# A change to a kernel

A Trainium2 kernel in Tile. Each change is traced through the code before it is run; then its result is given, and at the end why.

## The inputs

From the reference program:

~~~python
D_MODEL = 1024
BATCH = 1
SEQ = 512
DEPTH = 1
CHUNK = 64
D_MIX = D_MODEL
HEAD_DIM = 64
ATT_WIDTH = 3 * D_MIX // 8
ATT_HEADS = ATT_WIDTH // HEAD_DIM
ATT_PAST_CHUNKS = 8
ATT_BAND = (ATT_PAST_CHUNKS + 1) * CHUNK
REL_CLIP = 128
ML_WIDTH = 3 * D_MIX // 8
ML_HEADS = ML_WIDTH // HEAD_DIM
CONV_WIDTH = 4
GLA_WIDTH = D_MIX - ATT_WIDTH - ML_WIDTH
GLA_HEADS = 4
GLA_DV = GLA_WIDTH // GLA_HEADS
GLA_DK = GLA_DV // 2
GLA_KW = GLA_HEADS * GLA_DK
GLA_RANK = 16
GLA_TAU = 16.0
IN_SPLITS = (ATT_WIDTH, ATT_WIDTH, ATT_WIDTH, ATT_WIDTH,
             ML_WIDTH, ML_WIDTH, ML_WIDTH, ML_WIDTH, ML_HEADS, ML_HEADS, ML_WIDTH,
             GLA_KW, GLA_KW, GLA_WIDTH, GLA_RANK, GLA_WIDTH)
D_IN = sum(IN_SPLITS)
EPS = 1e-6
NEG = -1e30
MLA_HEADS = 8
QK_NOPE_DIM = 64
QK_ROPE_DIM = 32
QK_HEAD_DIM = QK_NOPE_DIM + QK_ROPE_DIM
V_HEAD_DIM = 64
Q_LORA_RANK = 256
KV_LORA_RANK = 128
ROPE_THETA = 10000.0
Q_BLOCK = 128
MLA_OUT = MLA_HEADS * V_HEAD_DIM
RWKV_HEADS = 8
def setup_inputs(seed=0):
    out = dict(first_inputs(seed))
    for name, value in second_inputs(seed + 1).items():
        if name != "x":
            out[name + "_2"] = value
    return out
def setup_inputs(seed=0):
    import zlib
    import numpy as np
    out = dict(_drawn_inputs(seed))
    spreads = {}
    factors = {'b_alpha': 2.772,
     'rel_bias': 7.004,
     'q_norm_g_2': 3.966,
     'kv_norm_g_2': 3.301,
     'mla_out_g_2': 4.472,
     'rwkv_w2_2': 8.0,
     'rwkv_a0_2': 4.002,
     'rwkv_a2_2': 4.034,
     'rwkv_k_k_2': 8.0,
     'rwkv_k_a_2': 5.991,
     'rwkv_gn_g_2': 6.605,
     'rwkv_gn_b_2': 7.302,
     'router_b_2': 3.964,
     'exp_b1_2': 8.0,
     'exp_b2_2': 6.427,
     'ln2_g_2': 2.809,
     'ln2_b_2': 2.863}
    for name, (base, spread) in spreads.items():
        noise = np.random.default_rng([zlib.crc32(name.encode()), seed]).standard_normal(out[name].shape)
        drawn = base * np.exp(spread * noise) if base else spread * noise
        out[name] = __import__('jax').numpy.asarray(drawn.astype(out[name].dtype))
    for name, factor in factors.items():
        out[name] = (out[name] * factor).astype(out[name].dtype)
    return out
~~~

## The kernel

This version passes the check below. Parts that the changes do not touch are left out, as marked.

~~~python
import numpy as np
from contextlib import ExitStack
from types import SimpleNamespace
import concourse.bass as bass
from concourse import mybir
F32 = mybir.dt.float32
F32R = mybir.dt.float32r
I32 = mybir.dt.int32
U32 = mybir.dt.uint32
U8 = mybir.dt.uint8
AF = mybir.ActivationFunctionType
OP = mybir.AluOpType
AX = mybir.AxisListType
PSUM = bass.MemoryType.PSUM
P = 128
S = 512
NT = S // P
# ... lines 18 to 45 left out
def constants():
# ... lines 47 to 74 left out
    hs = np.zeros((P, 2), np.float32)
    hs[:64, 0] = 1.0
    hs[64:, 1] = 1.0
    c["hsel"] = hs
# ... lines 79 to 83 left out
        self.tc, self.nc, self.I, self.ctx = tc, nc, I, ctx
# ... lines 85 to 133 left out
    nc, I = k.nc, k.I
# ... lines 135 to 144 left out
    k.one = k.t(cp, [P, 1], tag="one")
# ... lines 146 to 151 left out
        ps = k.t(psp, [P, S], tag="ps")
# ... lines 153 to 155 left out
def evac_split(k, ps, hi, lo, sc=None):
# ... lines 157 to 161 left out
        nc.scalar.activation(hi, ps, AF.Identity, scale=sc)
        nc.vector.scalar_tensor_tensor(out=lo, in0=ps, scalar=sc, in1=hi.bitcast(F32), op0=OP.mult, op1=OP.subtract)
def block1(k):
    nc, I, tc = k.nc, k.I, k.tc
    st = ExitStack()
    with st:
# ... lines 168 to 176 left out
        with body:
# ... lines 178 to 217 left out
            def proj_tok_pieces(c0, n, evac):
# ... lines 219 to 223 left out
                for i, (uh, ul) in enumerate(us):
                    for t in range(NT):
                        for j in range(kc):
                            kk = i * kc + j
                            ts = slice(t * P, (t + 1) * P)
                            k.mm3(pss[t][:, :n], hh[:, kk, ts], hl[:, kk, ts], uh[:, j], ul[:, j], kk == 0, kk == KD - 1)
# ... lines 230 to 235 left out
            ap = (k.pool("att", 1, None, body), k.pool("attw", 3, None, body))
# ... lines 237 to 266 left out
        def product(ps, t, i, u):
            for j in range(2):
                kk = i * 2 + j
                ts = slice(t * P, (t + 1) * P)
                k.mm3(ps, yh[:, kk, ts], yl[:, kk, ts], u[0][:, j], u[1][:, j], kk == order[0] * 2, kk == order[-1] * 2 + 1)
        def finish(ps, t, nh):
            ns = slice(nh * S, (nh + 1) * S)
            xt = x[:, t, ns]
# ... lines 275 to 277 left out
            nc.vector.tensor_mul(xt, xt, fg[:, ns])
# ... lines 279 to 307 left out
    k.nc.scalar.activation(th, ps, AF.Tanh, scale=0.5)
    k.nc.vector.scalar_tensor_tensor(out=out, in0=th, scalar=1.0, in1=ps, op0=OP.add, op1=OP.mult)
def log_sigmoid(k, pool, out, x, n, rows, bias):
    nc = k.nc
    a = k.t(pool, [P, n], tag="ls_a", bufs=1)
    m = k.t(pool, [P, n], tag="ls_m", bufs=1)
    a, m = a[rows], m[rows]
    nc.scalar.activation(a, x, AF.Abs, bias=bias)
    nc.scalar.activation(a, a, AF.Exp, scale=-1.0)
    nc.scalar.activation(a, a, AF.Ln, bias=k.one[rows])
    nc.vector.tensor_scalar(out=m, in0=x, scalar1=bias, scalar2=0.0, op0=OP.add, op1=OP.min)
    nc.vector.tensor_sub(out, m, a)
def gla(k, proj_T, proj_tok, psp, y, ctx):
    nc, I = k.nc, k.I
    gp = k.pool("gla", 1, None, ctx)
    gw = k.pool("glaw", 2, None, ctx)
    q = k.t(gp, [P, S], tag="q")
    kt = k.t(gp, [P, S], tag="k")
    v = k.t(gp, [P, NT, 256], tag="v")
    ga = k.t(gp, [P, NT, 16], tag="ga")
    G = y[:, :, 768:1024]
    nm = I["gmask"].shape[1]
    masks = k.t(gp, [P, nm], U8, tag="masks")
    with k.tc.tile_pool(name="glam", bufs=1) as mp:
        raw = k.t(mp, [P, nm], tag="raw")
        nc.sync.dma_start(raw, I["gmask"])
        nc.vector.tensor_copy(masks, raw)
    bd = k.t(gp, [P, 256], tag="bd")
    nc.sync.dma_start(bd, I["bdiag"])
    gg = k.t(gp, [P, 256], tag="gg")
    nc.sync.dma_start(gg, I["rv"][0:1, RV["gla_g"]].to_broadcast([P, 256]))
    wa = k.t(gp, [16, P], tag="wa")
    nc.sync.dma_start(wa, I["w_alpha"])
    def ev_v(t, ps):
        nc.scalar.copy(v[:, t], ps[:, :256])
        nc.scalar.copy(ga[:, t], ps[:, 256:272])
    proj_tok(3724, 272, ev_v)
    pg = k.t(psp, [P, S], tag="ps")
    for t in range(NT):
        nc.tensor.transpose(pg[:16, t * P:(t + 1) * P], ga[:, t], k.ident)
    gaT = k.t(gp, [16, S], tag="gaT")
    nc.vector.tensor_copy(gaT, pg[:16])
    pa = k.t(psp, [P, S], tag="ps")
    nc.tensor.matmul(pa, wa, gaT, start=True, stop=True)
    la = k.t(gp, [P, S], tag="la")
    log_sigmoid(k, gw, la, pa, S, slice(0, P), k.pv[:, PV["b_alpha"]])
    nc.vector.tensor_scalar(out=la, in0=la, scalar1=1.0 / 16.0, scalar2=0.0, op0=OP.mult, op1=OP.min)
    zero = k.t(gp, [P, P], tag="zero")
    nc.vector.memset(zero, 0.0)
    b = k.t(gp, [P, S], tag="b")
    bl = k.t(gp, [P, S], tag="bl")
    def summed_from_start(b):
        for t in range(NT):
            ts = slice(t * P, (t + 1) * P)
            nc.vector.tensor_tensor_scan(out=b[:, ts], data0=la[:, ts], data1=zero, initial=0.0, op0=OP.add, op1=OP.add)
    summed_from_start(b)
    sl = LEVELS[-1]
    nc.vector.tensor_scalar_max(la, la, -140.0 / sl)
    summed_from_start(bl)
    def ev_qk(f, ps):
        if f == 0:
            nc.scalar.mul(q, ps, 32 ** -0.5)
        else:
            nc.scalar.copy(kt, ps)
    proj_T(3468, 256, ev_qk)
    def ev_g(t, ps):
        silu2(k, gw, G[:, t], ps[:, :256], 256, "gth")
        nc.vector.scalar_tensor_tensor(out=G[:, t], in0=G[:, t], scalar=0.5, in1=gg, op0=OP.mult, op1=OP.mult)
    proj_tok(3996, 256, ev_g)
    att = k.t(gp, [P, 4, NT, P], tag="att")
    nc.gpsimd.memset(att, 0.0)
    for n, s in enumerate(LEVELS + (0,)):
        X = k.t(gw, [P, S], tag="X")
        if s:
            nb = S // (2 * s)
            bv, Xv, qv, kv = (a.rearrange("p (n h s) -> p n h s", n=nb, h=2) for a in (b, X, q, kt))
            ref = bv[:, :, 0, s - 1:s].to_broadcast([P, nb, s])
            nc.vector.tensor_sub(Xv[:, :, 0], ref, bv[:, :, 0])
            nc.vector.tensor_sub(Xv[:, :, 1], bv[:, :, 1], ref)
            nc.scalar.activation(X, X, AF.Exp)
            nc.vector.tensor_mul(Xv[:, :, 0], Xv[:, :, 0], kv[:, :, 0])
            nc.vector.tensor_mul(Xv[:, :, 1], Xv[:, :, 1], qv[:, :, 1])
# ... lines 390 to 396 stand in the diff
            nc.vector.tensor_sub(vb(X), vb(bl), vb(bl)[:, :, sl // 2 - 1:sl // 2].to_broadcast([P, S // sl, sl]))
            L, R = (k.t(gw, [P, S], tag=t) for t in ("XL", "XR"))
            nc.scalar.activation(L, X, AF.Exp, scale=-1.0)
            nc.scalar.activation(R, X, AF.Exp)
            nc.vector.tensor_mul(L, L, kt)
# ... lines 402 to 417 stand in the diff
    dec = k.t(gp, [P, NT], tag="dec")
    nc.vector.tensor_copy(dec, eq.rearrange("p (n s) -> p n s", n=NT)[:, :, P - 1])
    nc.vector.tensor_mul(eq, eq, q)
    ek = k.t(gp, [P, NT, P], tag="ek")
    nc.vector.tensor_sub(ek, bend.to_broadcast([P, NT, P]), b.rearrange("p (n s) -> p n s", n=NT))
    nc.scalar.activation(ek, ek, AF.Exp)
    nc.vector.tensor_mul(ek, ek, kt.rearrange("p (n s) -> p n s", n=NT))
    pk = k.t(psp, [P, S], tag="ps")
    for t in range(NT - 1):
        nc.tensor.transpose(pk[:, t * P:(t + 1) * P], ek[:, t], k.ident)
    ekt = k.t(gp, [P, 3 * P], tag="ekt")
    nc.scalar.copy(ekt, pk[:, :3 * P])
    o = k.t(gp, [P, NT, 256], tag="o")
    state = None
    for t in range(NT):
        ts = slice(t * P, (t + 1) * P)
        po = k.t(psp, [P, S], tag="ps")
        if state is not None:
            nc.tensor.matmul(po[:, :256], eq[:, ts], state, start=True, stop=False)
        for h in range(4):
            nc.tensor.matmul(po[:, h * 64:(h + 1) * 64], att[:, h, t], v[:, t, h * 64:(h + 1) * 64],
                             start=state is None, stop=state is None or h == 3)
        nc.scalar.copy(o[:, t], po[:, :256])
        if t < NT - 1:
            pst = k.t(psp, [P, S], tag="ps")
            nc.tensor.matmul(pst[:, :256], ekt[:, ts], v[:, t], start=True, stop=True)
            new = k.t(gw, [P, 256], tag="state")
            nc.vector.tensor_mul(new, pst[:, :256], bd)
            if state is not None:
                nc.vector.scalar_tensor_tensor(out=new, in0=state, scalar=dec[:, t:t + 1], in1=new, op0=OP.mult, op1=OP.add)
            state = new
    head_norm(k, gw, o, None, G, G, 4)()
def head_norm(k, pool, num, rden, G, out, nh, gain=None):
    nc = k.nc
    nv = num if len(num.shape) == 4 else num.rearrange("p t (h d) -> p t h d", h=nh)
    ss = k.t(pool, [P, NT, nh], tag="hn_ss", bufs=1)
    sf = ss.rearrange("p t h -> p (t h)")
    for t in range(NT):
        sq = k.t(pool, [P, nh, 64], tag="hn_sq")
        nc.scalar.activation(sq, nv[:, t], AF.Square)
        nc.vector.tensor_reduce(out=ss[:, t], in_=sq, axis=AX.X, op=OP.add)
    if rden is not None:
        nc.vector.tensor_mul(sf, sf, rden)
        nc.vector.tensor_mul(sf, sf, rden)
    k.rsqrt(sf, sf, NT * nh, 1.0 / 64, EPS)
    if rden is not None:
        nc.vector.tensor_mul(sf, sf, rden)
    def apply():
        for t in range(NT):
            sq = k.t(pool, [P, nh, 64], tag="hn_sq")
            nc.vector.tensor_mul(sq, nv[:, t], ss[:, t].unsqueeze(2).to_broadcast([P, nh, 64]))
            h3 = lambda a: a.rearrange("p (h d) -> p h d", h=nh)
            if gain is None:
                nc.vector.tensor_mul(h3(out[:, t]), sq, h3(G[:, t]))
            else:
                nc.vector.tensor_mul(sq, sq, h3(gain))
                nc.vector.scalar_tensor_tensor(out=h3(out[:, t]), in0=h3(G[:, t]), scalar=1.0, in1=sq, op0=OP.add, op1=OP.mult)
    return apply
def mlstm(k, proj_T, proj_tok, psp, psb, y, mp, mw, more, step, early):
    nc, I = k.nc, k.I
    gctx = ExitStack()
    tp = k.pool("mlt", 1, None, gctx)
    gate = k.t(mp, [P, NT, 38], tag="gate")
    nc.gpsimd.memset(gate, 0.0)
    A = y[:, :, 384:768]
    v = k.t(mp, [P, NT, 6, 65], tag="v")
    nc.gpsimd.memset(v, 1.0)
    gg = k.t(mp, [P, 384], tag="gg")
    nc.scalar.dma_start(gg, I["rv"][0:1, RV["ml_g"]].to_broadcast([P, 384]))
    nsel = k.t(mp, [38, 6, P], F32R, tag="nsel")
    nc.vector.scalar_tensor_tensor(
        out=nsel, in0=k.ident[0:38, 0:6].unsqueeze(2).to_broadcast([38, 6, P]), scalar=-1.0,
        in1=k.ident[0:38, 32:38].unsqueeze(2).to_broadcast([38, 6, P]), op0=OP.mult, op1=OP.subtract)
    def ev_o(t, ps):
        nc.scalar.copy(gate[:, t, 0:6], ps[:, 384:390])
        nc.scalar.copy(gate[:, t, 32:38], ps[:, 390:396])
        nc.scalar.activation(A[:, t], ps[:, :384], AF.Tanh, scale=0.5)
    proj_tok(2688, 396, ev_o)
    pg = k.t(psb, [P, S], tag="ps")
    for t in range(NT):
# ... lines 498 to 544 left out
    def head(h):
        hs = slice((h % 2) * 64, (h % 2) * 64 + 64)
# ... lines 547 to 549 left out
        for j in range(NT):
# ... lines 551 to 556 left out
            nc.tensor.matmul(ps[:, :n], qk[hs, 3 + h // 2, j * P:(j + 1) * P], qk[hs, h // 2, j * P:], start=True, stop=True)
# ... lines 558 to 584 left out
def attention(k, proj_T, proj_tok, psp, y, ap, aw, step):
    nc, I = k.nc, k.I
# ... lines 587 to 604 left out
    def head(i, h, st):
        hs = slice((h % 2) * 64, (h % 2) * 64 + 64)
# ... lines 607 to 612 left out
        yield from softmax_pv(k, aw, psp, qk[hs, h // 2, i * P:(i + 1) * P], qk[hs, 3 + h // 2], bias[:, h],
# ... lines 614 to 616 left out
        if h == 5:
            nc.vector.reciprocal(st.sums, st.sums)
            nc.vector.tensor_mul(y[:, i, 0:384].rearrange("p (h d) -> p h d", h=6),
                                 st.po[:, :384].rearrange("p (h d) -> p h d", h=6),
                                 st.sums.unsqueeze(2).to_broadcast([P, 6, 64]))
# ... lines 622 to 633 left out
def softmax_pv(k, pool, psp, qT, kT, bias, v, out, total, i, scale):
    nc = k.nc
    L = (i + 1) * P
    ps = k.t(psp, [P, S], tag="ps")
    nc.tensor.matmul(ps[:, :L], qT, kT[:, :L], start=True, stop=True)
    s = k.t(pool, [P, S], tag="s")
    mx = k.t(pool, [P, 1], tag="mx")
    nc.vector.tensor_tensor_reduce(out=s[:, :L], in0=ps[:, :L], in1=bias[:, S - L:], scale=1.0, scalar=-3.0e38,
                                   op0=OP.add, op1=OP.max, accum_out=mx)
    nc.vector.tensor_scalar_mul(mx, mx, -scale)
    nc.scalar.activation(s[:, :L], s[:, :L], AF.Exp, bias=mx, scale=scale, accum_out=total)
# ... lines 645 to 649 left out
    nc.any.tensor_copy(pT[:, :L], pt[:, :L])
# ... lines 651 to 681 left out
def bcast(k, pool, name, tag, n=None, off=0, bufs=None):
# ... lines 683 to 685 left out
    k.nc.scalar.dma_start(t, k.I["rv"][0:1, sl.start + off:sl.start + off + n].to_broadcast([P, n]))
# ... lines 687 to 694 left out
def rope_tables(k, psp):
    nc, I = k.nc, k.I
# ... lines 697 to 699 left out
    with ExitStack() as st:
# ... lines 701 to 711 left out
        nc.vector.tensor_mul(ang, pf.unsqueeze(2).to_broadcast([P, NT, 16]), invf.unsqueeze(1).to_broadcast([P, NT, 16]))
# ... lines 713 to 724 left out
        ps = k.t(psp, [P, S], tag="ps")
# ... lines 726 to 775 left out
        ps = k.t(self.psp, [P, S], tag="ps")
# ... lines 777 to 800 left out
    row = lambda sl: k.I["rv"][0, sl].rearrange("(p c) -> p c", p=P)
# ... lines 802 to 814 left out
def mod_row(k, pool, name, tag, lo=0, n=D, bufs=None):
    t = k.t(pool, [P, n], tag=tag, bufs=bufs)
    v = MR[name]
    k.nc.scalar.dma_start(t, k.modr[v:v + 1, lo:lo + n].to_broadcast([P, n]))
# ... lines 819 to 832 left out
class Block2:
# ... lines 834 to 856 left out
    def inputs(self, t, x, pool, psp):
# ... lines 858 to 865 left out
        ts = slice(t * P, (t + 1) * P)
        for i in range(2):
# ... lines 868 to 877 left out
            else:
                b3 = lambda a: a[:, ks].unsqueeze(2).to_broadcast([P, 4, P])
                nc.vector.tensor_mul(h, p3, b3(self.sc))
                nc.vector.tensor_add(h, h, b3(self.sh))
            nc.scalar.copy(self.hh[:, ks, ts], h)
            nc.vector.tensor_sub(self.hl[:, ks, ts], h, self.hh[:, ks, ts])
# ... lines 884 to 925 left out
    def residual(self, ctx):
# ... lines 927 to 929 left out
        for nh in range(2):
            ns = slice(nh * S, (nh + 1) * S)
            eg, eb = (mod_row(k, p, n, n, nh * S, S) for n in ("emb_g", "emb_b"))
            for t in range(NT):
                ts = slice(t * P, (t + 1) * P)
                x = k.t(p, [P, S], tag="x", bufs=2)
                nc.sync.dma_start(x, self.xd[ts, ns])
                nc.gpsimd.tensor_mul(x, x, eg)
                nc.gpsimd.tensor_add(x, x, eb)
                nc.sync.dma_start(self.base[ts, ns], x)
        zero = k.t(p, [P, S], tag="x", bufs=2)
        nc.gpsimd.memset(zero, 0.0)
        for t in range(NT + 1):
            nc.sync.dma_start(self.yd[t * P:(t + 1) * P].rearrange("p (a n) -> p a n", a=2), zero.unsqueeze(1).to_broadcast([P, 2, S]))
# ... lines 944 to 977 left out
        nc, I = k.nc, k.I
# ... lines 979 to 1013 left out
        k.nc.scalar.activation(out, ps, AF.Identity, scale=self.c["om"][:, f:f + 1])
# ... lines 1015 to 1041 left out
    def feature(self, f, km, rm):
# ... lines 1043 to 1088 left out
        rb = rn.unsqueeze(2).to_broadcast([P, 8, 64])
# ... lines 1090 to 1112 left out
        ps = k.t(self.psp, [P, S], tag="ps")
# ... lines 1114 to 1116 left out
    def removal(self, q):
        k = self.k
        nc, c = k.nc, self.c
        for a in range(2):
            hs = slice(a * 64, (a + 1) * 64)
            ps = k.t(self.psp, [P, S], tag="ps")
            for t in range(NT):
                ts = slice(t * P, (t + 1) * P)
                nc.tensor.matmul(ps[:, ts], q.be[hs, ts], q.ar[hs, 0, ts], start=True, stop=True)
            nc.vector.tensor_mul(q.mb.rearrange("p (t a) n -> p t a n", a=2)[:, :, a], ps.rearrange("p (t n) -> p t n", t=NT),
                                 c["mmask"][:, 1:2].to_broadcast([P, NT, P]))
            yield
        for i in range(0, NI, 4):
            X = k.t(self.rt, [P, 4, P], tag="X", bufs=1)
            nc.vector.tensor_mul(X.rearrange("p i (b t) -> p i b t", t=16),
                                 q.mb[:, i:i + 4].rearrange("p i (b t) -> p i b t", t=16),
                                 c["dblk"].unsqueeze(1).unsqueeze(3).to_broadcast([P, 4, 8, 16]))
            nc.vector.tensor_reduce(out=q.cb[:, i:i + 4], in_=X.rearrange("p i (b t) -> p i t b", t=16), axis=AX.X, op=OP.add)
    def substitute(self, qs):
# ... lines 1136 to 1149 left out
        for j in range(1, 16):
            if j % 4 == 0:
                yield
            nc.vector.tensor_mul(tb[:, :j, :j], yb[:, :j, :j], ab[:, :j, j].unsqueeze(1).to_broadcast([P, j, j]))
# ... lines 1154 to 1157 left out
    def invert(self, f):
# ... lines 1159 to 1167 left out
        for i4 in range(0, NI, 4):
            nc.vector.tensor_mul(b4(Y[:, i4:i4 + 4]), cb[:, i4:i4 + 4].unsqueeze(2).to_broadcast([P, 4, 8, 16]),
                                 c["dblk"].unsqueeze(1).unsqueeze(3).to_broadcast([P, 4, 8, 16]))
# ... lines 1171 to 1176 left out
        for s in (16, 32):
            half = lambda a, j: a.rearrange("p a (n two s) -> p a n two s", two=2, s=s)[:, :, :, j]
            m4 = lambda j: (c["xymask"][:, 2 * (s // 32) + j].rearrange("p (n s) -> p n s", s=s).unsqueeze(1)
                            .to_broadcast([P, 4, 64 // s, s]))
            v4 = lambda ps: ps.rearrange("p (a n) -> p a n", a=4)
            for i4 in range(0, NI, 4):
# ... lines 1183 to 1195 left out
                nc.vector.copy_predicated(half(X[:, ii], 0), m4(0), half(v4(px), 0))
                nc.vector.copy_predicated(half(Y[:, ii], 1), m4(1), half(v4(py), 1))
# ... lines 1198 to 1205 left out
        py = ps_of()
# ... lines 1207 to 1210 left out
    def chain(self, f):
# ... lines 1212 to 1225 left out
        for t in range(NT):
# ... lines 1227 to 1246 left out
            R = k.t(self.rp, [P, P], tag=f"cb{f}")
            nc.scalar.copy(R, pr[:, :P])
            yield
            pa = ps_of()
            for a in range(2):
                nc.tensor.matmul(pa[:, hw(a)], Y[:, 2 * t + a], R[:, hw(a)], start=True, stop=True)
# ... lines 1253 to 1283 left out
    def gates(self, f, t0):
# ... lines 1285 to 1287 left out
        ts = slice(t0, t0 + 2)
# ... lines 1289 to 1291 left out
        row = lambda n: c[n][:, fs].unsqueeze(1).to_broadcast([P, 2, P])
# ... lines 1293 to 1297 left out
        nc.vector.tensor_mul(h3(B), h3(q.vt[:, ts]),
                             q.bon[:, ts].rearrange("p t h -> p (t h)").unsqueeze(2).to_broadcast([P, 4, 64]))
# ... lines 1300 to 1303 left out
    def group_norm(self, o, A, B):
# ... lines 1305 to 1312 left out
        for h, hs in enumerate(H):
            nc.scalar.activation(sq, o[:, hs], AF.Square, bias=mean[:, h:h + 1], accum_out=var[:, h:h + 1])
        k.rsqrt(var, var, 2, 1.0 / 64, GN_EPS)
        for h, hs in enumerate(H):
            nc.vector.scalar_tensor_tensor(out=o[:, hs], in0=o[:, hs], scalar=mean[:, h:h + 1], in1=A[:, hs], op0=OP.add, op1=OP.mult)
        for h, hs in enumerate(H):
            nc.vector.scalar_tensor_tensor(out=o[:, hs], in0=o[:, hs], scalar=var[:, h:h + 1], in1=B[:, hs], op0=OP.mult, op1=OP.add)
    def mla_lat(self, lp):
        k = self.k
        nc, I = k.nc, k.I
# ... lines 1323 to 1325 left out
        for ch in range(2):
# ... lines 1327 to 1329 left out
            for i, (uh, ul) in enumerate(us):
                for t in range(NT):
                    o = pss[t // 2][:, (t % 2) * 208:(t % 2 + 1) * 208]
                    yield
                    for j in range(4):
                        kk = i * 4 + j
                        ts = slice(t * P, (t + 1) * P)
                        k.mm3(o, self.hh[:, kk, ts], self.hl[:, kk, ts], uh[:, j], ul[:, j],
# ... lines 1338 to 1350 left out
    def mla_proj(self, ctx):
        k = self.k
        nc, I = k.nc, k.I
# ... lines 1354 to 1374 left out
        ps = k.t(self.psp, [P, S], tag="ps")
# ... lines 1376 to 1381 left out
        for t in range(NT):
            ps = k.t(self.mmp, [P, S], tag="ps")
            ts = slice(t * P, (t + 1) * P)
            k.mm3(ps, qh[:, 2, ts], ql[:, 2, ts], uh[:, 0], ul[:, 0], True, True)
# ... lines 1386 to 1388 left out
        nc, I = k.nc, k.I
# ... lines 1390 to 1393 left out
        ps = k.t(self.psp, [P, S], tag="ps")
# ... lines 1395 to 1407 left out
    def mla_attend(self):
# ... lines 1409 to 1413 left out
        def head(g, i, h, st):
# ... lines 1415 to 1431 left out
            nc.vector.tensor_mul(h3(o, 2), h3(st.po, 2), sums.unsqueeze(2).to_broadcast([P, 2, 64]))
# ... lines 1433 to 1442 left out
        yield from staggered([head(g, i, h, sts[g]) for g in range(4) for i in range(NT) for h in range(2)])
        yield from self.mla_out()
    def mla_out(self):
# ... lines 1446 to 1457 left out
        for nh in range(2):
            ns = slice(nh * S, (nh + 1) * S)
            nc.sync.dma_start(buf[:, nh], k.modr[MR["gt1"]:MR["gt1"] + 1, ns].to_broadcast([P, S]))
        wo = k.I["w_o"].rearrange("(k p) n -> p k n", p=P)
        def units(k0, nh, parts):
            return [k.unit(wo[:, k0 + kk:k0 + kk + 1, nh * S:(nh + 1) * S], 1, S, pp and [a.unsqueeze(1) for a in pp],
# ... lines 1464 to 1468 left out
        for nh in range(2):
            ns = slice(nh * S, (nh + 1) * S)
            us = units(0, nh, own())
            for t in range(NT):
                ts = slice(t * P, (t + 1) * P)
                x = buf[:, 2 + t % 2]
                nc.sync.dma_start(x, self.base[ts, ns])
                ps = k.t(self.psp, [P, S], tag="ps")
                for kk, (uh, ul) in enumerate(us):
                    k.mm3(ps, mix[kk][0][:, ts], mix[kk][1][:, ts], uh[:, 0], ul[:, 0], kk == 0, kk == 3)
# ... lines 1479 to 1483 left out
                nc.sync.dma_start(self.base[ts, ns], x)
# ... lines 1485 to 1495 left out
class Tail:
# ... lines 1497 to 1511 left out
    def mix_out(self, b):
# ... lines 1513 to 1516 left out
        with ExitStack() as st:
# ... lines 1518 to 1524 left out
            def finish(t, nh, ps, r):
                ns = slice(nh * S, (nh + 1) * S)
                x = x3[t][:, ns]
# ... lines 1528 to 1561 left out
    def router(self, psp):
        k = self.k
        nc, I, p = k.nc, k.I, self.mp
        self.rw = k.t(p, [P, KD, E], tag="rws")
        ps = k.t(psp, [P, S], tag="ps")
        with ExitStack() as st:
            rw = k.t(k.pool("rwd", 1, None, st), [P, KD, E], tag="rw")
            nc.scalar.dma_start(rw, I["router_w"].rearrange("(k p) n -> p k n", p=P))
            nc.vector.tensor_mul(self.rw, rw, k.modc[:, 2].unsqueeze(2).to_broadcast([P, KD, E]))
            for kk in range(KD):
                nc.tensor.matmul(ps[:, :E], k.ones, self.rw[:, kk], start=kk == 0, stop=kk == KD - 1)
            for kk in range(KD):
                nc.tensor.matmul(ps[:, E:2 * E], k.modc[:, 3, kk:kk + 1].to_broadcast([P, P]), rw[:, kk], start=kk == 0, stop=kk == KD - 1)
# ... lines 1575 to 1610 left out
    def route(self, t, rt, pool):
# ... lines 1612 to 1617 left out
        L = k.t(pool, [P, E], tag="L")
        c = k.t(pool, [P, E], tag="c")
        nc.vector.scalar_tensor_tensor(out=c, in0=self.rsum, scalar=rt.mv[:, 2:3], in1=self.rb, op0=OP.mult, op1=OP.add)
        nc.vector.scalar_tensor_tensor(out=L, in0=pl[:, :E], scalar=rt.mv[:, 1:2], in1=c, op0=OP.mult, op1=OP.add)
# ... lines 1622 to 1624 left out
        nc.vector.max(out=v8, in_=L)
        nc.vector.max_index(out=i8, in_max=v8, in_values=L)
        nc.vector.tensor_copy(r.idf[:, t], i8[:, 0:TOPK])
        oh = self.one_hot(t, pool)
        nc.vector.tensor_reduce(out=r.mask[:, t], in_=oh.rearrange("p k e -> p e k"), axis=AX.X, op=OP.add)
# ... lines 1630 to 1632 left out
        nc.tensor.matmul(pp[:, :E], r.strict, r.mask[:, t], start=False, stop=True)
        nc.vector.scalar_tensor_tensor(out=r.pm[:, t], in0=pp[:, :E], scalar=1.0, in1=r.mask[:, t], op0=OP.add, op1=OP.mult)
        if t + 1 < NT:
            nc.vector.tensor_add(r.before[:, t + 1], r.before[:, t], r.mask[:, t])
# ... lines 1637 to 1644 left out
        nc.vector.tensor_mul(tmp, oh, g.unsqueeze(2).to_broadcast([P, TOPK, E]))
# ... lines 1646 to 1649 left out
    def pick(self, pool, ps, e, tiles):
# ... lines 1651 to 1654 left out
        nc.vector.scalar_tensor_tensor(out=pick, in0=r.iota.unsqueeze(1).to_broadcast([P, n, P]), scalar=1.0,
                                       in1=r.pm[:, a:a + n, e:e + 1].to_broadcast([P, n, P]), op0=OP.add, op1=OP.is_equal)
        for i, t in enumerate(tiles):
            nc.tensor.matmul(ps, pick[:, i], r.val[:, t, e], start=t == 0, stop=t == NT - 1)
    def one_hot(self, t, pool):
        r = self.r
        oh = self.k.t(pool, [P, TOPK, E], tag="oh")
        self.k.nc.vector.tensor_tensor(out=oh, in0=r.iota[:, 0:E].unsqueeze(1).to_broadcast([P, TOPK, E]),
                                       in1=r.idf[:, t].unsqueeze(2).to_broadcast([P, TOPK, E]), op=OP.is_equal)
        return oh
    def route_setup(self, pool):
# ... lines 1666 to 1670 left out
        r.mask = k.t(pool, [P, NT, E], tag="mask")
        r.before = k.t(pool, [P, NT, E], tag="before")
# ... lines 1673 to 1695 left out
    def slots(self, pool, es, ps=None):
# ... lines 1697 to 1710 left out
    def counts(self, pool):
# ... lines 1712 to 1714 left out
        nc.vector.tensor_add(tot, r.before[:, NT - 1], r.mask[:, NT - 1])
# ... lines 1716 to 1726 left out
    def make_lists(self, pool):
# ... lines 1728 to 1739 left out
        for t in range(NT):
            tmp = k.t(pool, [P, TOPK, E], tag="tmp")
            nc.vector.tensor_mul(tmp, self.one_hot(t, pool), r.pos[:, t].unsqueeze(1).to_broadcast([P, TOPK, E]))
# ... lines 1743 to 1753 left out
    def experts(self, ctx):
        k = self.k
        nc, I, tc = k.nc, k.I, k.tc
# ... lines 1757 to 1761 left out
        at = lambda e: self.idx[:, e:e + 1]
# ... lines 1763 to 1768 left out
        for e in range(E):
# ... lines 1770 to 1772 left out
            y = self.expert(st.pop(e), self.eye[:, e:e + 1].to_broadcast([2 * E, P]), self.gate[:, e:e + 1], *self.weight(e), mid)
# ... lines 1774 to 1792 left out
    def more(self, e, blk):
# ... lines 1794 to 1803 left out
        of = lambda w, i, cs: w[:, bass.ds(e, 1), 2 * i:2 * i + 2, cs].rearrange("p a k n -> p (a k) n")
        y = self.expert(x, pick.to_broadcast([2 * E, P]), slots[:, 1:2].bitcast(F32),
# ... lines 1806 to 1826 left out
        ps = k.t(self.psp, [P, S], tag="ps")
# ... lines 1828 to 1833 left out
    def expert(self, x, pick, gate, units1, units2, mid=None):
# ... lines 1835 to 1840 left out
        with ExitStack() as order:
            if self.prev is not None:
                order.enter_context(tc.issue_after(self.prev))
            for nh in range(2):
                pss = [k.t(self.mmp, [P, S], tag="mm") for _ in range(2)]
                for i in range(4):
                    wh, wl = self.pre.pop(0) if self.pre else k.unit(units1(nh, i), 2, D)
                    for j in range(2):
                        kk = 2 * i + j
                        for n in range(2):
                            ns = slice(n * S, (n + 1) * S)
                            k.mm3(pss[n], xh[:, kk], xl[:, kk], wh[:, j, ns], wl[:, j, ns], kk == 0, False)
# ... lines 1853 to 1863 left out
        for i in range(4):
            wh, wl = k.unit(units2(i), 2, D, after=uts if i >= I2 else glu if i >= I1 else ())
            for j in range(2):
                kk = 2 * i + j
                for n in range(2):
                    ns = slice(n * S, (n + 1) * S)
                    uh, ul = us[kk // 4]
                    last = k.mm3(pss[n], uh[:, kk % 4], ul[:, kk % 4], wh[:, j, ns], wl[:, j, ns], kk == 0, kk == KD - 1)
# ... lines 1872 to 1890 left out
    def last_rows(self, n):
        k = self.k
        ns = slice(n * S, (n + 1) * S)
        self.lrow = [mod_row(k, self.mw, name, name, n * S, S, 1) for name in ("gt2", "ln1_g", "ln1_b")]
        b2 = k.t(self.mw, [P, S], tag="b2", bufs=1)[0:E]
        k.nc.scalar.dma_start(b2, k.I["b2"][:, ns])
# ... lines 1897 to 1904 left out
        ps = k.t(self.psp, [P, S], tag="ps")
# ... lines 1906 to 1917 left out
    def final(self, out):
# ... lines 1919 to 1927 left out
        def total(t):
            x, y, s = self.x3[t], ys[t], tiny[:, t]
            for n, ns in enumerate(H):
                nc.vector.tensor_mul(y[:, ns], y[:, ns], gt2[n])
# ... lines 1932 to 1934 left out
        def norm(t):
            x, s = self.x3[t], tiny[:, t]
            k.rsqrt(s[:, 1:2], s[:, 1:2], 1, 1.0 / D, LN_EPS)
            for n, ns in enumerate(H):
                nc.vector.scalar_tensor_tensor(out=x[:, ns], in0=x[:, ns], scalar=s[:, 0:1], in1=g[n], op0=OP.add, op1=OP.mult)
                nc.vector.scalar_tensor_tensor(out=x[:, ns], in0=x[:, ns], scalar=s[:, 1:2], in1=b[n], op0=OP.mult, op1=OP.add)
# ... lines 1941 to 2025 left out
    I = {n[3:]: nc.dram_tensor(n, a.shape, mybir.dt.from_np(a.dtype), kind="ExternalInput").ap() for n, a in arrays.items()}
# ... lines 2027 to 2031 left out
~~~

## The check

Each version is built for the chip and then run in the instruction-level simulator with its race detector on. The run must end, and the outputs must be finite and agree with the reference within bounds. A version can fail by a data race, a semaphore race, a deadlock, NaN or inf, wrong values, a read of memory that it has not written, or a refusal by the build. The simulator fills memory that was never written with NaN and refuses most reads of bytes that still belong to an earlier tile. Tile gives a tile its slot at its first write; tiles of one tag take their slots in the order in which the code first writes them, while other ready work may be reordered; a deadlock over slots is found when the kernel is built. The race detector takes semaphore waits and drains, with what follows from them, as order. Queue order serves between TensorE's matmuls and transposes, except in the row-tile case below; on another engine it does not order a compute instruction's write after an earlier compute instruction's read, whatever the distance. It also counts as data races, when nothing orders them, two engines on one PSUM bank and 32-partition quadrant, reads included; two matmuls from different row tiles of one tiling mode into one bank and quadrant; and two Pool instructions in which different Q7 cores both read or both write the same 16 partitions, the cores being counted from each operand's start partition. A wait on an engine's compute instruction covers its earlier compute instructions. Most reads of SBUF or PSUM bytes last written under another tensor's name are refused, padding included.

## Change 1, to the kernel above

~~~diff
--- before.py
+++ after.py
@@ -390,7 +390,7 @@
             L = R = X
             w = 64
             second = lambda a: a.rearrange("p (n h s) -> p n h s", h=2, s=s)[:, :, 1]
-            to = lambda h: att[:, h].rearrange("p t (n h s) -> p t n h s", h=2, s=s)[:, :, :, 1]
+            to = att.rearrange("p a t (n h s) -> p (a t) n h s", h=2, s=s)[:, :, :, 1]
             ns = 64 // s
         else:
             vb = lambda a: a.rearrange("p (n s) -> p n s", s=sl)
@@ -402,16 +402,17 @@
             nc.vector.tensor_mul(R, R, q)
             w = P
             second = lambda a: a
-            to = lambda h: att[:, h].unsqueeze(2)
+            to = att.rearrange("p a t (n s) -> p (a t) n s", n=1)
             ns = 1
-        mask = masks[:, n * 64:n * 64 + w].rearrange("p (n s) -> p n s", n=ns).unsqueeze(1).to_broadcast([P, NT, ns, w // ns])
-        for h in range(4):
-            hs = slice(h * 32, (h + 1) * 32)
+        nh = P // w
+        mask = masks[:, n * 64:n * 64 + w].rearrange("p (n s) -> p n s", n=ns).unsqueeze(1).to_broadcast([P, nh * NT, ns, w // ns])
+        for h in range(0, 4, nh):
             ps = k.t(psp, [P, S], tag="ps")
-            for i in range(NT):
-                ts = slice(i * P, (i + 1) * P)
-                nc.tensor.matmul(ps[:, i * w:(i + 1) * w], L[hs, ts], second(R[hs, ts]), start=True, stop=True)
-            nc.vector.copy_predicated(to(h), mask, ps[:, :NT * w].rearrange("p (t n s) -> p t n s", t=NT, n=ns))
+            for j in range(nh * NT):
+                hs = slice((h + j // NT) * 32, (h + j // NT + 1) * 32)
+                ts = slice(j % NT * P, (j % NT + 1) * P)
+                nc.tensor.matmul(ps[:, j * w:(j + 1) * w], L[hs, ts], second(R[hs, ts]), start=True, stop=True)
+            nc.vector.copy_predicated(to[:, h * NT:(h + nh) * NT], mask, ps.rearrange("p (t n s) -> p t n s", t=nh * NT, n=ns))
     bend = b.rearrange("p (n s) -> p n s", n=NT)[:, :, P - 1:P]
     eq = k.t(gp, [P, S], tag="eq")
     nc.scalar.activation(eq, b, AF.Exp)
~~~

### Trace

1. The diff, hunk by hunk.
- Hunk 1: in the `s` branch (`w = 64`), `to` changes from a per-head lambda to one view of `att`, with head and tile merged into `(a t)`, taking the second half of each `2s` block.
- Hunk 2, first part: in the `s == 0` branch (`w = P`), `to` becomes `att` viewed as `p (a t) n s` with `n=1`.
- Hunk 2, second part: new `nh = P // w`. `mask` is broadcast to `nh * NT` rows. The head loop steps by `nh`. Each `ps` tile (pool `psp`, tag `ps`, `[P, S]`) receives `nh * NT` matmuls with `hs` depending on `j`. One `copy_predicated` reads the whole of `ps`.

2. The `to` views. `att` is `[P, 4, NT, P]`, so the head stride is 512 elements and the tile stride 128. Can `(a t)` merge? 512 = 4 × 128, so the merged dim has 16 entries at step 128. In the `s` branch the last 128 columns split as `n = 128/(2s) = 64/s`, `h = 2`, `s`. After the rearrange the dims are `p, (a t), n, h, s`. The index `[:, :, :, 1]` selects `h = 1` and leaves `[P, 16, 64/s, s]`. In the `s == 0` branch the shape is `[P, 16, 1, 128]`. Both are SBUF views with the partition in dim 0 and three free dims.

3. Slices and shapes for `w = 64`: `nh = 2`, `h` runs over 0 and 2.
- `h = 0`: `to[:, 0:8]` is heads 0 and 1. `h = 2`: `to[:, 8:16]` is heads 2 and 3.
- `mask` is `[P, 8, 64/s, s]`, since `w // ns = s`.
- `ps.rearrange(t=8, n=ns)` on 512 columns gives 512 / (8 × 64/s) = s, hence `[P, 8, 64/s, s]`.
All three operands of `copy_predicated` agree, and only one of them, `ps`, lies in PSUM.

4. Slices and shapes for `w = P`: `nh = 1`, `h` runs over 0, 1, 2, 3. `j` runs 0 to 3, `j // NT = 0`, so `hs` is `h*32:(h+1)*32` throughout, `ts` is tile `j`, and the output columns are `j*128:(j+1)*128`. `to[:, 4h:4h+4]` is head `h`, shape `[P, 4, 1, 128]`, as are `mask` and the `ps` view. Each `ps` tile here is written from one partition range of `L` and `R` only.

5. Index mapping for `w = 64`, by hand.
- `h = 0, j = 0`: `hs = 0:32`, `ts = 0:128`, columns 0:64, row 0 of `to` (head 0, tile 0).
- `j = 3`: `hs = 0:32`, `ts = 384:512`, columns 192:256, row 3 (head 0, tile 3).
- `j = 4`: `hs = 32:64`, `ts = 0:128`, columns 256:320, row 4 (head 1, tile 0).
- `j = 7`: `hs = 32:64`, `ts = 384:512`, columns 448:512, row 7.
- `h = 2, j = 0`: `hs = 64:96`, row 8 (head 2, tile 0). `j = 7`: `hs = 96:128`, columns 448:512, row 15 (head 3, tile 3).
`j % NT * P` parses as `(j % NT) * P`. Every score block lands at its own head and tile, so the arithmetic is unchanged.

6. Is any byte read before it is written? The read widened from `ps[:, :NT * w]` to all of `ps`. For `w = 64`, 8 × 64 = 512 columns are written. For `w = 128`, 4 × 128 = 512. The stationary operand `L[hs, ts]` has 128 columns, so all 128 partitions are written. `att` is filled by `nc.gpsimd.memset(att, 0.0)` under the same name before any predicated copy, and `masks` by `nc.vector.tensor_copy(masks, raw)`. Nothing unwritten is read.

7. Do the written-bits spoil the values? Every matmul has `start=True, stop=True`. The Trainium skill, page "PSUM — Partial Sum Buffer", states that such a first matmul clears the bits of the bank but leaves the data, and overwrites its own columns. No matmul here accumulates, so eight blocks in one bank keep their values as far as the bits go.

8. Bank size and slots. `[P, S]` in fp32 is 512 × 4 = 2048 bytes per partition, exactly one bank. Each `s` level now takes two `ps` tiles in place of four, each released after its `copy_predicated`. Two of four copies per level are gone, and with them the separate tile per head. No new tag and no added space appear, and no tile of the tag is held while the next is awaited, so no slot cycle forms.

9. Which row tiles write one bank? The contraction dim is `hs`, 32 partitions. The Trainium skill, page "TensorE: Matmul & The Clock Gate", states that the row of the tile position follows from the start partition of the two SBUF operands, and that matmuls with K = 32 in distinct row groups run concurrently, starting a few nanoseconds apart. The removed code allocated `ps` inside `for h in range(4)`, so each tile saw one `hs`: one row tile per bank. In the new code, by step 5, with `h = 0`:
- `j = 0..3`: operands start at partition 0, row tile 0.
- `j = 4..7`: operands start at partition 32, row tile 32.
Both groups have K = 32 and M = 128, the same tiling mode. Both write the one bank of `ps`, on partitions 0 to 127, all four quadrants. Disjoint columns (0:256 against 256:512) do not separate them, since the rule goes by bank and quadrant. With `h = 2`, row tiles 64 and 96 meet in the same way.

10. Does anything order `j = 3` before `j = 4`? Between the two lines there is no other instruction: the `copy_predicated` comes after `j = 7`. `L` and `R` are both `X`, fully written by the two `tensor_mul` lines before the loop, so any wait for `X` is met at `j = 0` and says nothing of TensorE completion. Tile gives two TensorE writes into one tile queue order only. The check accepts queue order between TensorE instructions except across row tiles, and names two matmuls from different row tiles of one mode into one bank and quadrant as a data race. The PSUM page cited in step 7 says the same of the chip: software has to synchronise such writes, and they raise a collision. No semaphore wait or drain stands between these matmuls, so the pair is unordered.

11. When is it met? The loop runs over `LEVELS + (0,)`. `LEVELS` is defined in lines left out; `sl = LEVELS[-1]` shows it is not empty, and the division by `sl` shows a nonzero entry. So at least one level takes the `s` branch with `w = 64`, before the final `s == 0` level.

12. Weighing. Shapes, indices, coverage of reads, written-bits and slots all close (steps 2 to 8), so the build should accept the kernel and the values would be right if ordered. The one fault is the pair of row tiles in one bank from steps 9 and 10. It does not depend on timing, since it follows from the operands and from the missing wait or drain between the matmuls. The forecast is a data race in `gla`, at the first `s` level, `h = 0`, when the matmul `j = 4` from row tile 32 writes the bank already written from row tile 0.

Verdict before the run: it fails with a data race (chance of passing: 5 in 100).

### Result

The version failed with a data race.

~~~text
PsumBankConflict: PSUM bank conflict (core 0): PE WRITE(ps_97_628) and the earlier PE WRITE(ps_97_628) both use PSUM bank 6, partitions 0-31, and nothing orders them: the earlier instruction is PE instruction #285 and engine PE is only synchronized with PE instructions through #185. PSUM collision: two Tensor Engine matmuls from different row tiles (stationary operands at SBUF partitions 0 and 32, tiling mode 32x128) write the same PSUM bank quadrant (partitions 0-127 and 0-127) without ordering. The PE array runs different row tiles of one tiling mode concurrently; on trn2 this is NRT error 1004 (PSUM_COLLISION) at 4 or more fp32 columns per matmul and silently wrong sums at 1-2 columns.
Prior Instruction I-632 :  PE Matmult out=[dt.float32@ps_97_628_set+192:[[512, 128], [1, 64]]] in=[dt.float32@X_96_622_set+448:[[512, 32], [1, 64]], dt.float32@X_96_622_set+384:[[512, 32], [1, 128]]] start_tensor_calc=True stop_tensor_calc=True tile_size=(32, 128) tile_position=(0, 0) 
Current Instruction I-633 :  PE Matmult out=[dt.float32@ps_97_628_set+256:[[512, 128], [1, 64]]] in=[dt.float32@X_96_622_set+16448:[[512, 32], [1, 64]], dt.float32@X_96_622_set+16384:[[512, 32], [1, 128]]] start_tensor_calc=True stop_tensor_calc=True tile_size=(32, 128) tile_position=(32, 0) 
~~~

## Trying a fix

Steps 9 and 10 found this fault. I-632 writes `ps` columns 192:256 from row tile 0 (`j = 3`); I-633 writes 256:320 from row tile 32 (`j = 4`), with PE synchronized only through #185. The repair tried here is to order the two heads yet keep the shared bank and the merged `copy_predicated`.

~~~diff
--- before.py
+++ after.py
@@ -412,4 +412,6 @@
                 hs = slice((h + j // NT) * 32, (h + j // NT + 1) * 32)
                 ts = slice(j % NT * P, (j % NT + 1) * P)
+                if j and j % NT == 0:
+                    nc.vector.tensor_copy(ps[:, j * w:j * w + 1], ps[:, j * w - 1:j * w])
                 nc.tensor.matmul(ps[:, j * w:(j + 1) * w], L[hs, ts], second(R[hs, ts]), start=True, stop=True)
             nc.vector.copy_predicated(to[:, h * NT:(h + nh) * NT], mask, ps.rearrange("p (t n s) -> p t n s", t=nh * NT, n=ns))
~~~

At `j = 4` the new copy reads column 255, written by `j = 3`, and writes column 256, which `j = 4` overwrites. TensorE must therefore wait for VectorE, which waited for the first head. Tile also serializes the two engines within the bank, so `j = 5..7` stay behind the copy. No slot or space is added. The remaining risks are scheduling of the extra cross-engine round trip and a fault hidden by this one. Chance of passing: 90 in 100.

The patched version passed the check.

The run confirms that the patched version passes the check; it was not run on a chip. The one-column `tensor_copy` cures the fault by real waits, TensorE behind VectorE behind the first head, and keeps the shared bank and the merged `copy_predicated`. It gives up the overlap of the two heads' row tiles and adds a VectorE instruction for each pair of heads. With `w = P` it is never issued, as `j` stays below 4.

## Why change 1 failed

The rule that decides the case is in the message and in the Trainium skill, page "PSUM — Partial Sum Buffer": matmuls from different row tiles of one tiling mode may not write one bank and quadrant at once, and software must synchronise them. The two agree. A chip would be harmed: at 64 columns per matmul, overlapping writes raise error 1004 (not run on a chip). Before the change, `hs` was fixed for each `ps` tile, so each tile was written from one row tile.

The trace in hindsight. The forecast was right, and steps 9 and 10 decided it. Step 11 rested partly on left-out lines, the definition of `LEVELS`; the message settles it, since the output is 64 columns wide, which is the `s` branch. The build accepted the kernel, as step 12 expected. The message names only the first pair of step 9, not the second, row tiles 64 and 96 at `h = 2`. The patched version keeps that pair, with the copy between its heads, and passed. Its passing values also bear out the mapping of step 5 and the written-bits argument of step 7.

To carry over. When a change packs more matmuls into one PSUM tile, list the start partition of the SBUF operands for each one. Matmuls from different row tiles of one tiling mode that would write the same bank and quadrant need separate PSUM tiles, or a wait or an explicit drain between them; disjoint columns and queue order do not suffice.
